# A change to a kernel

A Trainium2 kernel in raw Bass. Each change is traced through the code before it is run; then its result is given, and at the end why.

## The inputs

From the reference program:

~~~python
D_MODEL = 1024
BATCH = 1
SEQ = 512
DEPTH = 1
N_META = 16
GRID_W = 64
Q_BLOCK = 128
HEAD_DIM = 64
ROPE_THETA = 10000.0
EPS = 1e-6
A_HEADS = 8
A_KV_HEADS = 2
A_GROUP = A_HEADS // A_KV_HEADS
A_WIDTH = A_HEADS * HEAD_DIM
A_KV_WIDTH = A_KV_HEADS * HEAD_DIM
B_HEADS = 4
B_VDIM = 2 * HEAD_DIM
B_WIDTH = B_HEADS * B_VDIM
MIX_WIDTH = A_WIDTH + B_WIDTH
IN_WIDTH = A_WIDTH + 2 * A_KV_WIDTH + 3 * B_WIDTH
D_FF = -(-8 * D_MODEL // (3 * 256)) * 256
MLA_HEADS = 8
MLA_Q_RANK = 384
MLA_KV_RANK = 256
MLA_NOPE_DIM = 64
MLA_ROPE_DIM = 32
MLA_V_DIM = 64
MLA_QK_DIM = MLA_NOPE_DIM + MLA_ROPE_DIM
FOX_HEADS = 8
FOX_HEAD_DIM = 64
FOX_WIDTH = FOX_HEADS * FOX_HEAD_DIM
MIX_WIDTH_2 = MLA_HEADS * MLA_V_DIM + FOX_WIDTH
BLOCK_Q = 128
IN_SPLITS = (MLA_Q_RANK, MLA_KV_RANK, MLA_ROPE_DIM, FOX_WIDTH, FOX_WIDTH, FOX_WIDTH, FOX_HEADS)
IN_WIDTH_2 = sum(IN_SPLITS)
PEER_HEADS = 8
N_KEYS = 128
N_EXPERTS = N_KEYS * N_KEYS
PEER_QDIM = 256
PEER_HALF = PEER_QDIM // 2
def setup_inputs(seed=0):
    out = dict(first_inputs(seed))
    for name, value in second_inputs(seed + 1).items():
        if name != "x":
            out[name + "_2"] = value
    return out
def setup_inputs(seed=0):
    import zlib
    import numpy as np
    out = dict(_drawn_inputs(seed))
    spreads = {}
    factors = {'a_q_norm_g': 8.0,
     'a_k_norm_g': 8.0,
     'b_lambda_k1': 8.0,
     'b_lambda_q2': 8.0,
     'b_ada_2': 7.54,
     'norm1_g_2': 8.0,
     'mla_qa_g_2': 8.0,
     'mla_kva_g_2': 8.0,
     'w_uq_2': 2.899,
     'mla_q_g_2': 8.0,
     'mla_k_g_2': 8.0,
     'fox_q_g_2': 8.0,
     'fox_k_g_2': 8.0,
     'norm2_g_2': 8.0}
    for name, (base, spread) in spreads.items():
        noise = np.random.default_rng([zlib.crc32(name.encode()), seed]).standard_normal(out[name].shape)
        drawn = base * np.exp(spread * noise) if base else spread * noise
        out[name] = __import__('jax').numpy.asarray(drawn.astype(out[name].dtype))
    for name, factor in factors.items():
        out[name] = (out[name] * factor).astype(out[name].dtype)
    return out
~~~

## The kernel

This version passes the check below. Parts that the changes do not touch are left out, as marked.

~~~python
from contextlib import ExitStack
import numpy as np
import concourse.bass as bass
from concourse import mybir
ALU = mybir.AluOpType
ACT = mybir.ActivationFunctionType
F32 = mybir.dt.float32
F32R = mybir.dt.float32r
I32 = mybir.dt.int32
U32 = mybir.dt.uint32
AX = mybir.AxisListType
P = 128
D = 1024
KD = D // P
# ... lines 15 to 21 left out
HD = 64
SCALE = HD ** -0.5
LAM_INIT = 0.2
MLA_QK = 96
MLA_SCALE = MLA_QK ** -0.5
QR, KVR = 384, 256
LAT = 680
HEADS2 = 16
PH, TOPK, NKEYS = 8, 16, 128
SLOTS = PH * TOPK
DT = T - 1
DN = DT * P
# ... lines 34 to 41 stand in the diff
UR, VR, GB, RW = 3, 3, 4, 3
NCAND = 16 + 15 * 8
FIRST_ROW, LAST_ROW = 4, NE - AHEAD
LOW = -3.0e38
MASK = -(2.0 ** 100)
CH = 2048
# ... lines 48 to 55 left out
WR = 6
C_G1, C_GF, C_N1, C_N2, C_BADA, C_QA, C_KVA, NCOL = 0, 8, 16, 24, 32, 80, 83, 85
K_ID, K_TRIU, K_MASK, K_ONES, K_IOTA, K_FREQ, NCONST = 0, 128, 256, 384, 512, 528, 544
RA_ROPE, RA_SUB, RA_LAM, NRA = 0, 512, 640, 896
# ... lines 60 to 66 left out
def build(nc, wst, wada, x_in, meta_in, cols_in, rowsa_in, rowsb_in, rope_in, const_in, pos_in,
          subk_in, peer_u, peer_v, out):
    ctx = ExitStack()
    with ctx:
        def sb(name, shape, dt=F32):
            return ctx.enter_context(nc.sbuf_tensor(name, shape, dt))
        def sem(name):
            return ctx.enter_context(nc.semaphore(name))
        def cut(arena, at, *dims):
            n = int(np.prod(dims))
            v = arena[:, at:at + n]
            if len(dims) == 2:
                return v.rearrange("p (a b) -> p a b", a=dims[0])
            if len(dims) == 3:
                return v.rearrange("p (a b c) -> p a b c", a=dims[0], b=dims[1])
            return v
# ... lines 83 to 86 left out
        ps = ctx.enter_context(nc.psum_tensor("ps", [P, 8, 512], F32))
        x = sb("x", [P, T, D])
        big_at = -(-nc.sbuf_base // 32) * 32
        big = sb("big", [P, WR * CH + 4224])
        r2 = sb("r2", [P, 17312])
        r2_at = big_at + 4 * (WR * CH + 4224)
# ... lines 93 to 97 left out
        rowsa = sb("rowsa", [P, NRA - 512])
# ... lines 99 to 106 left out
        ident = const[:, K_ID:K_ID + P]
# ... lines 108 to 112 left out
        ring = cut(big, 0, WR, CH)
        hT = cut(big, WR * CH, KD, KEYS)
# ... lines 115 to 145 left out
        def halves(name, byte, n):
            return nc.alloc_sbuf_tensor_at(name, [P, n], F32R, offset=byte)
        w_hi_f = halves("w_hi", r2_at + 4 * 8192, 2 * CH)
        w_lo_f = halves("w_lo", big_at, WR * CH)
        h_hi_f = halves("h_hi", big_at + 4 * WR * CH, KD * KEYS)
        h_lo_f = halves("h_lo", r2_at + 4 * 13216, KD * 512)
        mid_f = halves("mid", r2_at + 4 * 4096, 2 * CH)
        mid_hi, mid_lo = cut(mid_f, 0, 2, CH), cut(mid_f, 0, KD, 512)
        a_hi_f = halves("a_hi", big_at + 4 * WR * CH, 2 * D)
        a_lo_f = halves("a_lo", big_at + 4 * (WR * CH + 2 * D), 2 * D)
        a_hi, a_lo = cut(a_hi_f, 0, 2, 2, 512), cut(a_lo_f, 0, 2, 2, 512)
        h2_lo_f = halves("h2_lo", r2_at, KD * 512)
        w2_hi_f = halves("w2_hi", big_at + 4 * (WR * CH + 4224 + 17312), 2 * CH)
        h2_lo, w2_hi = cut(h2_lo_f, 0, KD, 512), cut(w2_hi_f, 0, 2, CH)
        o2_hi = cut(h2_lo_f, 0, 2, CH)
        h2_full = cut(r2, 0, KD, 512)
        w_hi, w_lo = cut(w_hi_f, 0, 2, CH), cut(w_lo_f, 0, WR, CH)
# ... lines 163 to 171 left out
        qktok = [[cut(r2, at, 8, MLA_QK), cut(r2, at + 768, 8, MLA_QK)] for at in (12960, 14496)]
# ... lines 173 to 177 left out
        latn = cut(big, WR * CH, 640)
        latT = cut(big, WR * CH + 640, 2, 5 * P)
        msq = cut(big, WR * CH + 1920, 2, 8, MLA_QK)
        rp = cut(big, WR * CH + 3456, 4, 8, 16)
        pair_r = cut(halves("pair_r", big_at + 4 * (WR * CH + 3968), 2 * P), 0, 2, P)
        prob2 = cut(big, WR * CH, 4, 512)
        probT2 = cut(big, WR * CH + 2048, 2, 512)
# ... lines 185 to 198 left out
        keys = cut(r1, 10720, NKEYS)
        r1_at = big_at + 4 * (WR * CH + 4224 + 17312)
        hd_hi = cut(halves("hd_hi", r1_at + 4 * 4096, KD * DN), 0, KD, DN)
        hd_lo = cut(halves("hd_lo", r1_at + 4 * (4096 + KD * DN), KD * DN), 0, KD, DN)
        uraw = cut(r2, 9216, UR, D)
        uT_hi = cut(halves("uT_hi", r2_at + 4 * (9216 + UR * D), D), 0, 2, KD // 2, P)
        uT_lo = cut(halves("uT_lo", r2_at + 4 * (10240 + UR * D), D), 0, 2, KD // 2, P)
        x_flat = x.rearrange("p t d -> p (t d)")
        act_ring = ([x_flat[:, DN * s:DN * s + DN] for s in range(INX)]
                    + [r2[:, DN * (AHEAD - 1 - s):DN * (AHEAD - s)] for s in range(INX, AHEAD)])
# ... lines 209 to 212 left out
        topi = cut(r2, 14912, T, 2 * SLOTS).bitcast(U32)
        besti = cut(r2, 15936, T, SLOTS).bitcast(U32)
        gate = cut(r2, 16448, T, SLOTS)
        gst = cut(r2, 16960, 2, T * PH)
        stage = [cut(big, NKEYS * HT * b, NKEYS, HT) for b in range(2)]
        one = [[cut(r1, CHUNK * P * (2 * b + a), CHUNK, P) for a in range(2)] for b in range(4)]
        slotT = [gates[:, 0, 0:384], gates[:, 0, 384:768], r1[:, 10240:10624]]
        xback = [cut(big, 8192 + D * i, D) for i in range(T)]
# ... lines 221 to 227 stand in the diff
        w_of = cut(big, 4096, 2, DN)
        ew_lo = cut(halves("ew_lo", big_at + 4 * 4096, 2 * DN), 0, 2, DN)
        ew_hi = cut(halves("ew_hi", big_at + 4 * (4096 + 2 * DN), 2 * DN), 0, 2, DN)
        v_hi = cut(halves("v_hi", big_at + 4 * 5632, 2 * D), 0, 2, D)
        vraw = cut(r1, 0, VR, D)
        v_lo = cut(halves("v_lo", r1_at, VR * D), 0, VR, D)
# ... lines 234 to 239 stand in the diff
        topf3 = cut(r1, 3392, 2, TOPK)
        wrap3 = cut(r1, 3424, TOPK)
        e3 = cut(r1, 3440, 2, TOPK)
        expf = cut(r1, 3472, TOPK)
        idx = cut(r1, 3488, SLOTS).bitcast(U32)
        dots = cut(r1, 3616, SLOTS)
        wts = cut(r1, 3744, SLOTS)
        u_by_key, v_by_key = (w.rearrange("(a b) d -> a b d", b=NKEYS) for w in (peer_u, peer_v))
        xd = nc.dram_tensor("xd", (T, P, D), F32).ap()
        gd = nc.dram_tensor("gd", (2 * DT, P, NKEYS * HT), F32).ap()
        x_in_s = [sem(f"x_in{t}") for t in range(5)]
        const_in_s, rope_in_s, rowsb_in_s = sem("const_in_s"), sem("rope_in_s"), sem("rowsb_in_s")
# ... lines 252 to 258 stand in the diff
        s_ready, max_ready, exp_done, comb_done, pt_ready, pta_done, ptb_done, av_ready, o_done = (
            sem(n) for n in ("s_ready", "max_ready", "exp_done", "comb_done", "pt_ready", "pta_done",
                             "ptb_done", "av_ready", "o_done"))
        once_act, once_dve = sem("once_act"), sem("once_dve")
        LAM_EXP, C_EXP, LOG, SINES = 1, 2, 3, 4
        LAM_SUMS, LOGITS, LOG_GATES, ANGLES, GATE_SUMS = 1, 2, 3, 4, 5
# ... lines 265 to 279 left out
            sem(n) for n in ("la_rms", "la_n", "la_tr", "la_T", "la_acc", "la_ev"))
        mq_red, mq_rms, mq_tok, mq_tr, mq_ev = (sem(n) for n in ("mq_red", "mq_rms", "mq_tok", "mq_tr", "mq_ev"))
        s2_ready, max2, exp2, pt2, pt2_done, av2, o2_done = (
            sem(n) for n in ("s2_ready", "max2", "exp2", "pt2", "pt2_done", "av2", "o2_done"))
        h2_tr, h2_ev, qp_acc, qp_ev, sk_acc, sk_ev = (
# ... lines 285 to 291 stand in the diff
        v_load = [sem(f"v_load{i}") for i in range(VR)]
        keys_acc, u_tr, u_hi_done, u_lo_done, v_hi_done, v_lo_done = (
            sem(n) for n in ("keys_acc", "u_tr", "u_hi_done", "u_lo_done", "v_hi_done", "v_lo_done"))
        a_acc, a_ready, w_done, ew_hi_done, ew_lo_done, v_acc = (
            sem(n) for n in ("a_acc", "a_ready", "w_done", "ew_hi_done", "ew_lo_done", "v_acc"))
        u_in = [sem(f"u_in{i}") for i in range(RW)]
        v_in = [sem(f"v_in{i}") for i in range(RW)]
        top3, gate3, idx_ready, dots_done, gelu_done, u_row, v_row = (
# ... lines 300 to 305 stand in the diff
        def chunk(eng, c):
            eng.wait_ge(w_load[c % WR], 16 * (c // WR + 1))
        def high_of(c):
            if c < W_GU:
                return (mid_hi if c < W_OUT + 2 else w2_hi)[:, (c - W_OUT) % 2, :]
# ... lines 311 to 330 left out
        for d in range(SLOTS):
# ... lines 332 to 334 left out
        rows3 += [(1, n) for n in range(SLOTS - 24, SLOTS)]
# ... lines 336 to 344 left out
            if n >= 2:
                for q in range(4):
                    eng.wait_ge(g_out[n % 2][q], 16 * (n // 2))
        def gates_out(eng, q):
            for b in range(2):
# ... lines 350 to 355 stand in the diff
        @block.sync
        def _(sp):
            for t in range(T):
                sp.dma_start(x[:, t, :], x_in[t]).then_inc(x_in_s[t], 16)
            for c in range(WR):
                sp.dma_start(ring[:, c, :], wst[c]).then_inc(w_load[c], 16)
            whole = (NCHUNK - WR) // WR
            with sp.Fori(0, whole) as i:
                for c in range(WR):
                    sp.wait_ge(w_used, i * WR + (c + 1))
                    sp.dma_start(ring[:, c, :], wst[bass.ds(i * WR + (WR + c), 1), :, :].rearrange("a p n -> p (a n)")
                                 ).then_inc(w_load[c], 16)
            for c in range(WR * (whole + 1), NCHUNK):
                sp.wait_ge(w_used, c - WR + 1)
                sp.dma_start(ring[:, c % WR, :], wst[c]).then_inc(w_load[c % WR], 16)
            def load_u(j):
                if j >= UR:
                    sp.wait_ge(u_tr, 2 * (j - UR) + 2)
                sp.dma_start(uraw[:, j % UR, :], u_by_key[:, j, :]).then_inc(u_load[j % UR], 16)
# ... lines 375 to 386 left out
            for j in range(UR):
# ... lines 388 to 391 left out
            for j in range(UR, AHEAD):
                load_u(j)
            sp.wait_ge(g_acc, DT * NCH)
            for i in range(VR):
                load_v(i)
            load_u(AHEAD)
            for b in range(2):
                load_gates(b)
            for j in range(AHEAD + 1, AHEAD + UR):
                load_u(j)
            for i in range(NE):
                if i + AHEAD + UR < NE:
                    load_u(i + AHEAD + UR)
# ... lines 405 to 408 left out
                if i == LAST_ROW + 4:
                    sp.wait_ge(u_row, SLOTS)
                    sp.wait_ge(v_row, SLOTS)
# ... lines 412 to 415 left out
            sp.dma_start(out[DT], xback[DT]).then_inc(y_out, 16)
            for t in range(DT):
# ... lines 418 to 421 left out
        def _(pool):
            pool.memset(qz, 0.0).then_inc(setup_pool, 1)
            def split(c):
                chunk(pool, c)
                pool.tensor_copy(high_of(c), ring[:, c % WR, :]).then_inc(w_hi_done, 1)
                pool.wait_ge(w_hi_done, split_no(c))
                pool.tensor_tensor(w_lo[:, c % WR, :], ring[:, c % WR, :], high_of(c).bitcast(F32),
# ... lines 429 to 449 left out
            pool.drain().then_inc(setup_pool, 1)
# ... lines 451 to 462 left out
            for t in range(1, DT):
# ... lines 464 to 466 left out
            for kind, n in rows3:
                rows, got, done, table = ((urows, u_in, u_row, peer_u), (vrows, v_in, v_row, peer_v))[kind]
                if kind == 0 and n % TOPK == 0:
                    pool.wait_ge(idx_ready, n // TOPK + 1)
                if n >= RW:
                    pool.wait_ge(done, n - RW + 1)
# ... lines 473 to 475 left out
        def _(act):
# ... lines 477 to 481 left out
            act.dma_start(rowsa[:], rowsa_in[:, 512:NRA].broadcast_to([P, NRA - 512])).then_inc(rope_in_s, 16)
            act.dma_start(rowsb[:], rowsb_in[:, D:NRB].broadcast_to([P, NRB - D])).then_inc(rowsb_in_s, 16)
            act.dma_start(pos[:], pos_in).then_inc(rowsb_in_s, 16)
            def norm(layer, tiles, junk):
                for t in tiles:
                    o, n = ln_base[layer] + t, rows_of(t)
                    if layer == 0:
                        act.wait_ge(x_in_s[t], 16)
                        if t == 0:
                            act.wait_ge(setup_dve, 1)
# ... lines 492 to 498 left out
                    act.activation(junk[0:n, t % 2, :], src, ACT.Square, scale=1 / 32, bias=zero[0:n, :],
# ... lines 500 to 510 left out
            def pj_evac(j):
# ... lines 512 to 514 left out
                if j == 0:
                    act.wait_ge(setup_pool, 1)
                b = ps[:, j % 4, 0:256].rearrange("p (c n) -> p c n", c=2)
                if n in (0, 1, 3, 4):
                    h = 4 * n if n < 2 else 8 + 4 * (n - 3)
                    act.activation(qz[0:64, h:h + 4:2, s:s + P], b[0:64], ACT.Copy)
                    act.activation(qz[64:P, h + 1:h + 4:2, s:s + P], b[64:P], ACT.Copy).then_inc(pj_ev, 1)
                elif n == 2:
                    act.activation(kTa[:, :, s:s + r], b[:, :, 0:r], ACT.Copy).then_inc(pj_ev, 1)
                else:
                    act.activation(kTb[:, 2 * (n - 5):2 * (n - 5) + 2, s:s + r], b[:, :, 0:r],
                                   ACT.Copy).then_inc(pj_ev, 1)
# ... lines 527 to 549 left out
            def high_part(c):
# ... lines 551 to 553 left out
                act.activation(high_of(c), ring[:, c % WR, :], ACT.Copy).then_inc(w_hi_done, 1)
# ... lines 555 to 562 left out
            def prob_evac(p):
# ... lines 564 to 566 left out
                act.activation(probT[:, p % 2, 0:512], ps[:, 4 + p % 2, :], ACT.Copy).then_inc(pta_done, 1)
# ... lines 568 to 574 left out
            for t in range(T):
                act.wait_ge(sub_sq, t + 1)
                act.activation(ost[:, 1, 4 * t:4 * t + 4], ost[:, 0, 4 * t:4 * t + 4], ACT.Sqrt,
                               bias=eps[:], scale=1 / 128).then_inc(sub_rms, 1)
            def mix_and_norm(first, layer, junk):
                for t in range(T + 1):
                    if t < T:
                        act.wait_ge(mixt_tr, first + t + 1)
                        act.activation(h_hi[:, :, t * P:(t + 1) * P],
                                       ps[:, 0:2, :].rearrange("p a (b n) -> p (a b) n", n=P),
                                       ACT.Copy).then_inc(mixt_ev, 1)
# ... lines 586 to 592 left out
            def high_act(g):
                if g >= 2:
                    act.wait_ge(w_used, W_DOWN + g - 1)
                act.activation(a_hi[:, g % 2], aT[:, 2 * g:2 * g + 2, :], ACT.Copy).then_inc(a_hi_done, 1)
# ... lines 597 to 599 left out
            act.activation(ctmp, crow, ACT.Exp, scale=-1.0, bias=zero[:]).then_inc(once_act, 1)
            for f in range(NF):
# ... lines 602 to 608 left out
                for g in range(2):
                    if f == gate_at[g] + 1:
                        act.wait_ge(gate_acc, g + 1)
                        act.activation(gates[:, g, :].rearrange("p (a b) -> p a b", a=2),
                                       ps[:, 4 + 2 * g:6 + 2 * g, :], ACT.Copy).then_inc(gate_ev, 1)
# ... lines 614 to 624 left out
            def fx_evac(k):
# ... lines 626 to 629 left out
                act.activation(dst[:, h:h + 4, t * P:(t + 1) * P],
                               ps[:, k % 4, :].rearrange("p (a n) -> p a n", a=4), ACT.Copy).then_inc(fx_ev, 1)
            def latent_squares(t):
                for i, (at, n) in enumerate(((0, QR), (QR, KVR))):
                    act.drain()
                    act.activation(lat_junk[:, 0:n], lat[:, t, at:at + n], ACT.Square, scale=n ** -0.5, bias=zero[:],
# ... lines 636 to 639 left out
            for j in range(9 * T):
# ... lines 641 to 646 left out
                if n < 3:
                    first = 256 * ((n + 2) % 3)
                    w = min(256, LAT - first)
                    act.activation(lat[:, t, first:first + w], b[:, 0:w], ACT.Copy)
                elif n < 7:
# ... lines 652 to 655 left out
                    act.activation(fsq, b, ACT.Square, scale=1 / 8, bias=zero[:])
                    act.activation(fraw[:, k % 2, :], b, ACT.Copy)
                else:
                    act.activation(v_fox[:, t, 256 * (n - 7):256 * (n - 6)], b, ACT.Copy)
# ... lines 660 to 675 left out
            act.activation(pair_r[:, 0, :], ident, ACT.Copy)
            act.activation(pair_r[:, 1, :], maskt, ACT.Copy)
            def latent_evac(t):
                for g in range(4):
                    dst = qT_mla if g < 2 else kT_mla
                    act.wait_ge(mq_tr, 4 * t + g + 1)
                    act.activation(dst[0:MLA_QK, 4 * (g % 2):4 * (g % 2) + 4, t * P:(t + 1) * P],
                                   ps[0:MLA_QK, 6 + g % 2, :].rearrange("p (a n) -> p a n", a=4),
                                   ACT.Copy).then_inc(mq_ev, 1)
            for t in range(T):
# ... lines 686 to 695 left out
                act.activation(qtok, ps[:, 2:4, 0:384].rearrange("p a (b n) -> p a b n", n=MLA_QK), ACT.Copy)
                kv = ps[:, 4:6, :].rearrange("p a (b n) -> p (a b) n", n=P)
                act.activation(ktok[:, :, 0:64], kv[:, :, 0:64], ACT.Copy)
                act.activation(v_mla[:, t, :].rearrange("p (h n) -> p h n", h=8), kv[:, :, 64:P], ACT.Copy)
                act.activation(ktok[:, :, 64:96], each(lat[:, t, 640:672], 8), ACT.Copy)
# ... lines 701 to 707 left out
                act.activation(mst[:, 1, t, :], mst[:, 0, t, :], ACT.Sqrt, bias=eps[:],
                               scale=1 / MLA_QK).then_inc(mq_rms, 1)
            latent_evac(T - 1)
            for i in range(T * HEADS2 + 1):
                if i < T * HEADS2:
# ... lines 713 to 716 left out
                    act.activation(prob2[:, i % 4, 0:(t + 1) * P], ps[:, i % 2, 0:(t + 1) * P], ACT.Exp,
                                   scale=MLA_SCALE if h < 8 else SCALE, bias=sst2[:, 1, i:i + 1],
                                   accum_out=sst2[:, 2, i:i + 1])
                    act.drain().then_inc(exp2, 1)
                if i >= 1:
# ... lines 722 to 726 left out
                    act.activation(probT2[:, u % 2, 0:n], ps[:, 2 + u % 2, 0:n], ACT.Copy).then_inc(pt2_done, 1)
            mix_and_norm(T, 3, xn4)
            act.wait_ge(h2_tr, 1)
            act.activation(h2.rearrange("p (a b) -> p a b", a=2), ps[:, 4:6, :], ACT.Copy).then_inc(h2_ev, 1)
            def u_high(s):
                act.wait_ge(u_tr, s + 1)
                if s >= 2:
                    act.wait_ge(a_acc, s - 1)
                act.activation(uT_hi[:, s % 2], ps[:, in_bank(s), :].rearrange("p (k n) -> p k n", k=KD // 2), ACT.Copy
                               ).then_inc(u_hi_done, 1)
            def v_high(i):
# ... lines 738 to 740 left out
                act.activation(v_hi[:, i % 2, :], vraw[:, i % VR, :], ACT.Copy).then_inc(v_hi_done, 1)
            def w_high(i):
                act.wait_ge(w_done, i + 1)
                if i >= 2:
                    act.wait_ge(v_acc, i - 1)
                act.activation(ew_hi[:, i % 2, :], w_of[:, i % 2, :], ACT.Copy).then_inc(ew_hi_done, 1)
            def gelu(j):
# ... lines 748 to 755 stand in the diff
                    if c >= 4:
                        act.wait_ge(sk_acc, c - 3)
                    act.activation(qpT[:, c % 4, :], ps[:, c % 4, :], ACT.Copy).then_inc(qp_ev, 1)
                if c >= 1:
                    act.wait_ge(sk_acc, c)
                    act.activation(scf[:, :, (c - 1) * P:c * P],
                                   ps[:, 4 + (c - 1) % 4, :].rearrange("p (t n) -> p t n", t=T),
                                   ACT.Copy).then_inc(sk_ev, 1)
# ... lines 764 to 785 stand in the diff
                    h, at = n * CHUNK // HT, n * CHUNK % HT
                    if at == 0:
# ... lines 788 to 794 stand in the diff
                        act.wait_ge(g_ev, n + 1)
# ... lines 796 to 809 stand in the diff
                act.wait_ge(top3, h + 1)
                g = gate[:, DT, TOPK * h:TOPK * h + TOPK]
                act.activation(g, g, ACT.Exp, bias=zero[:]).then_inc(gate3, 1)
            def gelu3(h):
                act.wait_ge(dots_done, h + 1)
                d = dots[:, TOPK * h:TOPK * h + TOPK]
                act.activation(d, d, ACT.Gelu_apprx_tanh, bias=zero[:]).then_inc(gelu_done, 1)
            for i in range(NE):
                s = 2 * (i + AHEAD)
                if i + AHEAD - 1 < NE:
                    gelu(i + AHEAD - 1)
                if s + 1 < 2 * NE:
                    u_high(s + 1)
# ... lines 823 to 825 left out
                if s + 2 < 2 * NE:
                    u_high(s + 2)
# ... lines 828 to 833 left out
        def _(v):
            v.memset(zero[:], 0.0)
            v.memset(eps[:], EPS)
            v.drain().then_inc(setup_dve, 1)
            def norm(layer, tiles, buf):
# ... lines 839 to 846 left out
                def evac(t):
# ... lines 848 to 862 left out
                    at = slice(t * P, t * P + n)
                    full, high, low = (h_full if layer == 1 else h2_full)[:, :, at], h_hi[:, :, at], (h_lo if layer == 1 else h2_lo)[:, :, at]
# ... lines 865 to 933 left out
            lq = rowsa[:, RA_LAM - 512:RA_LAM - 256].rearrange("p (a d) -> p a d", a=4)
# ... lines 935 to 944 left out
            def low_part(c):
                v.wait_ge(w_hi_done, split_no(c))
                v.tensor_tensor(w_lo[:, c % WR, :], ring[:, c % WR, :], high_of(c).bitcast(F32),
                                ALU.subtract).then_inc(w_lo_done, 1)
            def mixed_low(first, t, low):
                v.wait_ge(mixt_ev, first + t + 1)
                at = slice(t * P, (t + 1) * P)
                v.tensor_tensor(low[:, :, at], ps[:, 0:2, :].rearrange("p a (b n) -> p (a b) n", n=P),
                                h_hi[:, :, at].bitcast(F32), ALU.subtract).then_inc(mixt_lo, 1)
# ... lines 954 to 976 left out
            def head_out(i):
# ... lines 978 to 984 left out
                else:
                    at = 512 + P * h
# ... lines 987 to 1006 left out
            for t in range(T):
# ... lines 1008 to 1015 left out
                v.scalar_tensor_tensor(out=o, in0=o, scalar=1.0 - LAM_INIT,
                                       in1=each(rowsa[:, 0:P], 4), op0=ALU.mult, op1=ALU.mult).then_inc(mix_ready, 1)
# ... lines 1018 to 1047 left out
            for f in range(NF):
# ... lines 1049 to 1058 left out
                for g in range(2):
                    if f == gate_at[g] - 1:
                        scale = mod[:, 24 * g + KD:24 * g + 2 * KD]
# ... lines 1062 to 1070 left out
            for t in range(T):
                for half in range(2):
                    v.wait_ge(down_acc, 2 * t + half + 1)
                    xs = x[:, t, 512 * half:512 * half + 512]
                    v.tensor_tensor(xs, xs, ps[:, 2 * t + half, :], ALU.add).then_inc(down_add, 1)
# ... lines 1076 to 1128 left out
            v.wait_ge(setup_pool, 2)
            for k in range(17):
# ... lines 1131 to 1137 left out
                if k >= 1:
# ... lines 1139 to 1154 left out
                    at = HD if isk else HD + 1
# ... lines 1156 to 1244 left out
            for t in range(DT):
# ... lines 1246 to 1292 left out
            def rank_hot(a):
                v.tensor_tensor(hot[:, a], over(ranks[:, a, :], TOPK), each(iota, SLOTS), ALU.is_equal)
                return v.drain()
            def tile_ranks(t):
                v.tensor_copy(topf.rearrange("p a s -> p (a s)"), topi[:, t, :])
                pair_ranks(besti[:, t, :], rank_bits, ranks, wrap)
# ... lines 1299 to 1319 left out
            def u_low(s):
                v.wait_ge(u_hi_done, s + 1)
                v.tensor_tensor(uT_lo[:, s % 2], ps[:, in_bank(s), :].rearrange("p (k n) -> p k n", k=KD // 2),
                                uT_hi[:, s % 2].bitcast(F32), ALU.subtract).then_inc(u_lo_done, 1)
# ... lines 1324 to 1327 left out
            def w_mul(i):
# ... lines 1329 to 1331 left out
                v.wait_ge(a_ready, i + 1)
                if i >= 2:
                    v.wait_ge(v_acc, i - 1)
                v.tensor_tensor(w_of[:, i % 2, :].rearrange("p (t n) -> p t n", t=2 * DT), gring[:, b % 2, :, HT * (i % GB):HT * (i % GB) + HT],
                                act_ring[i % AHEAD].rearrange("p (t n) -> p t n", t=2 * DT), ALU.mult).then_inc(w_done, 1)
            def w_low(i):
# ... lines 1338 to 1371 stand in the diff
                                    ALU.is_equal)
                    for k in range(CHUNK):
                        at = CHUNK * c + k
                        mk = v.tensor_scalar(one[n % 4][1][:, k, :], keys, slotT[t][:, P + at:P + at + 1],
                                             slotT[t][:, 2 * P + at:2 * P + at + 1], ALU.is_equal, ALU.mult)
                    mk.then_inc(one_ready, 1)
                    if t < DT - 1 and c == 2:
# ... lines 1379 to 1390 stand in the diff
            w_low(0)
            def picks3(h):
                for a in range(2):
                    v.tensor_copy(topf3[:, a, :], topi[:, DT, SLOTS * a + TOPK * h:SLOTS * a + TOPK * h + TOPK])
                pair_ranks(besti[:, DT, TOPK * h:TOPK * h + TOPK], bits3, ranks3, wrap3)
# ... lines 1396 to 1402 left out
                v.scalar_tensor_tensor(out=expf, in0=e3[:, 0, :], scalar=float(NKEYS), in1=e3[:, 1, :], op0=ALU.mult, op1=ALU.add)
                v.drain()
                v.tensor_copy(idx[:, TOPK * h:TOPK * h + TOPK], expf).then_inc(idx_ready, 1)
            def weights3(h):
                at = slice(TOPK * h, TOPK * h + TOPK)
                s = DT * PH + h
                v.wait_ge(gate3, h + 1)
                v.tensor_reduce(gst[:, 0, s:s + 1], gate[:, DT, at], AX.X, ALU.add)
# ... lines 1411 to 1414 left out
                v.scalar_tensor_tensor(out=wts[:, at], in0=dots[:, at], scalar=gst[:, 1, s:s + 1], in1=gate[:, DT, at],
                                       op0=ALU.mult, op1=ALU.mult)
                v.drain()
            def dot_row(n):
                v.wait_ge(u_in[n % RW], 16 * (n // RW + 1))
                v.tensor_tensor_reduce(out=urows[n % RW], in0=urows[n % RW], in1=h2, scale=1.0, scalar=0.0, op0=ALU.mult,
# ... lines 1421 to 1436 left out
            def finish3():
# ... lines 1438 to 1443 left out
                v.tensor_tensor(xback[DT], xback[DT], yacc[:, 0, :], ALU.add).then_inc(y_ready, 1)
# ... lines 1445 to 1448 left out
            for i in range(NE):
                s = 2 * (i + AHEAD)
# ... lines 1451 to 1453 left out
                if s + 1 < 2 * NE:
                    u_low(s + 1)
# ... lines 1456 to 1460 left out
                if s + 2 < 2 * NE:
                    u_low(s + 2)
                for n in todo[1:]:
                    row3(n)
                for h, part in tops_at(i):
                    if part == 0:
                        key_tops(DT, h)
                        v.drain()
                    elif part == 1:
                        pair_tops(DT, h).then_inc(top3, 1)
# ... lines 1471 to 1476 left out
            for t in range(DT):
# ... lines 1478 to 1483 left out
        def _(pe):
            pe.wait_ge(const_in_s, 32)
            def norm(layer, tiles, buf):
                for t in tiles:
# ... lines 1488 to 1497 left out
                    for k in range(KD):
                        mm = pe.transpose(ps[:, b + k // 4, P * (k % 4):P * (k % 4) + n],
                                          buf[0:n, t % 2, P * k:P * k + P], ident[0:n, 0:n])
                    mm.then_inc(ln_tr, 1)
            norm(0, range(T + 1), xn)
            def linear(c, t, bank, r=P, w=256):
                wt = ring[:, c % WR, :].rearrange("p (k n) -> p k n", k=KD)
# ... lines 1505 to 1508 left out
            def pj_transposes(j):
# ... lines 1510 to 1514 left out
                for c in range(2):
                    mm = pe.transpose(ps[:, j % 4, P * c:P * c + r], tok[0:r, j % 3, P * c:P * c + P], ident[0:r, 0:r])
# ... lines 1517 to 1540 left out
            def prob_transposes(i):
# ... lines 1542 to 1550 left out
                for k in range(T):
                    pe.transpose(ps[:, 4 + i % 2, P * k:P * k + P], pr[:, P * k:P * k + P], ident)
                mm = pe.transpose(ps[0:META, 6 + i % 2, 0:P], pr[:, 512:KEYS], ident)
# ... lines 1554 to 1610 left out
            for f in range(NF):
# ... lines 1612 to 1614 left out
                w_parts = [w.rearrange("p (k u n) -> p k u n", k=KD, u=2)
                           for w in (high_of(W_GU + f), w_lo[:, (W_GU + f) % WR, :])]
# ... lines 1617 to 1623 left out
                if f in gate_at:
                    g = gate_at.index(f)
                    pe.wait_ge(gbc_ready, g + 1)
                    for k in range(KD):
                        mm = pe.matmul(ps[:, 4 + 2 * g + k // 4, P * (k % 4):P * (k % 4) + P], gbc[:, k, :], ident,
# ... lines 1629 to 1632 left out
            for f in range(NF):
# ... lines 1634 to 1636 left out
                w_parts = [w.rearrange("p (j n) -> p j n", j=2) for w in (high_of(c), w_lo[:, c % WR, :])]
                for t in range(T):
                    for half in range(2):
                        for i, (w, a) in enumerate(passes(w_parts, (a_hi[:, g % 2], a_lo[:, g % 2]))):
                            mm = pe.matmul(ps[:, 2 * t + half, :], a[:, f % 2, t * P:(t + 1) * P],
                                           w[:, f % 2, 512 * half:512 * half + 512],
# ... lines 1643 to 1648 left out
            def fx_transposes(k):
# ... lines 1650 to 1653 left out
                for c in range(4):
                    mm = pe.transpose(ps[:, k % 4, P * c:P * c + P], buf[:, c, :], ident)
# ... lines 1656 to 1683 left out
            uq = [ring[:, (W_LAT + k // 2) % WR, 768 * (k % 2):768 * (k % 2) + 768] for k in range(3)]
            ukv = ring[:, (W_LAT + 2) % WR, :].rearrange("p (k n) -> p k n", k=2)
            pe.wait_ge(fx_ev, 16)
            pe.wait_ge(p2_ev, 9 * T)
            def latent_out(t):
                for g in range(4):
# ... lines 1690 to 1693 left out
                    for c in range(4):
                        mm = pe.transpose(ps[0:MLA_QK, 6 + g % 2, P * c:P * c + P], buf[:, 4 * (g % 2) + c, :], ident)
                    mm.then_inc(mq_tr, 1)
            for t in range(T):
                pe.wait_ge(la_n, t + 1)
                for k in range(5):
                    bank, at = (0, P * k) if k < 3 else (1, P * (k - 3))
                    mm = pe.transpose(ps[:, bank, at:at + P], latn[:, P * k:P * k + P], ident)
# ... lines 1702 to 1706 left out
                for half in range(2):
                    for k in range(3):
                        pe.matmul(ps[:, 2 + half, 0:384], lT[:, k, :], uq[k][:, 384 * half:384 * half + 384],
                                  start=(k == 0), stop=(k == 2))
                for half in range(2):
                    for k in range(2):
                        mm = pe.matmul(ps[:, 4 + half, :], lT[:, 3 + k, :], ukv[:, k, 512 * half:512 * half + 512],
# ... lines 1714 to 1721 left out
            for i in range(NU + 2):
# ... lines 1723 to 1732 left out
                if 1 <= i <= NU:
# ... lines 1734 to 1737 left out
                    for k in range(u // HEADS2 + 1):
                        mm = pe.transpose(ps[:, 2 + u % 2, P * k:P * k + P], prob2[:, u % 4, P * k:P * k + P], ident)
# ... lines 1740 to 1754 left out
            for k in range(KD):
                mm = pe.transpose(ps[:, 4 + k // 4, P * (k % 4):P * (k % 4) + P], hT[:, k, DT * P:T * P], ident)
            mm.then_inc(h2_tr, 1)
            pe.wait_ge(subk_in_s, 16)
            for c in range(17):
                if c < 16:
# ... lines 1761 to 1764 left out
                    wt = ring[:, w % WR, :].rearrange("p (k n) -> p k n", k=KD)
# ... lines 1766 to 1768 left out
                    mm.then_inc(qp_acc, 1)
# ... lines 1770 to 1781 left out
            def u_transposes(s):
                if s >= 2 * NE:
                    return
                j, half = s // 2, s % 2
                if half == 0:
                    pe.wait_ge(u_load[j % UR], 16 * (j // UR + 1))
# ... lines 1788 to 1811 stand in the diff
                for t in tiles:
                    for half in range(2):
                        for n, (vv, w) in enumerate(passes((v_hi[:, i % 2], v_lo[:, i % VR]), (ew_hi[:, i % 2], ew_lo[:, i % 2]))):
                            mm = pe.matmul(ps[:, 2 + 2 * t + half, :], w[:, P * t:P * t + P], vv[:, 512 * half:512 * half + 512],
                                           start=(i == 0 and n == 0), stop=(i == NE - 1 and n == 2))
                if tiles[-1] == DT - 1:
                    mm.then_inc(v_acc, 1)
            def slot_transposes(t):
                pe.wait_ge(picks_ready, t + 1)
                if t >= 1:
                    pe.wait_ge(slot_ready, t)
                for k, src in enumerate((picks[t][:, 0, :], picks[t][:, 1, :], gate[:, t, :])):
                    mm = pe.transpose(ps[:, 2, P * k:P * k + P], src, ident)
                mm.then_inc(slot_tr, 1)
            pe.wait_ge(qp_ev, 16)
            pe.wait_ge(sk_ev, 16)
# ... lines 1828 to 1854 stand in the diff
                    u_transposes(s + 1)
                    experts_out(i, [0])
                    hidden(s)
                    u_transposes(s + 2)
                    experts_out(i, [1, 2])
                    hidden(s + 1)
                else:
                    experts_out(i, [0, 1, 2])
def _chunks(w, np):
    k, n = w.shape
    w = np.pad(w, ((0, 0), (0, -n % 256)))
    return w.reshape(k // P, P, -1, 256).transpose(2, 1, 0, 3).reshape(-1, P, CH)
def kernel(**inputs):
# ... lines 1868 to 1873 left out
    gu = _np.stack([g["w_gate"][0], g["w_up"][0]]).reshape(2, KD, P, NF, P).transpose(3, 2, 1, 0, 4).reshape(NF, P, CH)
    down = g["w_down"][0].reshape(NF // 2, 2, P, D).transpose(0, 2, 1, 3).reshape(NF // 2, P, CH)
# ... lines 1876 to 1879 left out
    uq01 = _np.pad(_np.concatenate([uq[0], uq[1]], axis=1), ((0, 0), (0, CH - 1536)))
    uq2 = _np.pad(uq[2], ((0, 0), (0, CH - 768)))
    ukv = g["w_ukv_2"].reshape(2, P, D).transpose(1, 0, 2).reshape(P, CH)
# ... lines 1883 to 1893 left out
    rowsa = _np.concatenate([*gains, g["b_subln_g"][0], g["b_lambda_q1"][0], g["b_lambda_k1"][0], g["b_lambda_q2"][0],
# ... lines 1895 to 1917 left out
    arrays = {
        "wst": wst, "wada": wada, "x_in": g["x"].reshape(T, P, D), "meta_in": g["meta_tokens"], "cols_in": cols,
        "rowsa_in": rowsa, "rowsb_in": rowsb, "rope_in": rope, "const_in": const,
        "pos_in": g["positions_2"].reshape(T, P).T,
        "subk_in": g["sub_keys_2"].reshape(16, NKEYS, P).transpose(2, 0, 1).reshape(P, CH),
# ... lines 1923 to 1932 left out
~~~

## The check

Each version is built for the chip and then run in the instruction-level simulator with its race detector on. The run must end, and the outputs must be finite and agree with the reference within bounds. A version can fail by a data race, a semaphore race, a deadlock, NaN or inf, wrong values, a read of memory that it has not written, or a refusal by the build. The simulator fills memory that was never written with NaN and refuses most reads of bytes that still belong to an earlier tile.

## Change 1, to the kernel above

~~~diff
--- before.py
+++ after.py
@@ -34,8 +34,8 @@
 NE = NKEYS
 AHEAD = 26
 INX = 10
-FIRST = 11
-EVERY = 8
+FIRST = 9
+LAST = AHEAD - 3
 HT = P // 2
 CHUNK = 4
 NCH = P // CHUNK
@@ -221,7 +221,7 @@
         hot = cut(r2, 0, 2, SLOTS, TOPK)
         rank_bits = cut(r2, 14368, 2, SLOTS).bitcast(U32)
         ranks = cut(r2, 14624, 2, SLOTS)
-        wrap = cut(big, NKEYS * P, SLOTS)
+        wrap = rowsa[:, 0:SLOTS]
         topf = cut(r1, 11104, 2, SLOTS)
         picks = [v.rearrange("p (a s) -> p a s", a=2) for v in (gates[:, 0, 768:1024], r1[:, 10848:11104], rowsb[:, 0:256])]
         gring = cut(big, 0, 2, 2 * DT, GB * HT)
@@ -234,6 +234,7 @@
         urows = [cut(big, 8192 + D * i, D) for i in range(RW)]
         vrows = [cut(big, 8192 + D * (RW + i), D) for i in range(RW)]
         yacc = cut(big, 8192 + 2 * RW * D, 2, D)
+        minus = halves("minus", big_at + 4 * (WR * CH + 4096), P)[:]
         hot3 = cut(r1, 3072, TOPK, 16)
         ranks3 = cut(r1, 3328, 2, TOPK)
         bits3 = cut(r1, 3360, 2, TOPK).bitcast(U32)
@@ -252,7 +253,7 @@
         crow_in_s, subk_in_s = sem("crow_in_s"), sem("subk_in_s")
         w_load = [sem(f"w_load{i}") for i in range(WR)]
         w_used = sem("w_used")
-        setup_pool, setup_dve, rope_ready = sem("setup_pool"), sem("setup_dve"), sem("rope_ready")
+        setup_pool, setup_dve = sem("setup_pool"), sem("setup_dve")
         ln_rms, ln_xn, ln_tr, ln_hT = sem("ln_rms"), sem("ln_xn"), sem("ln_tr"), sem("ln_hT")
         pj_acc, pj_raw, pj_red, pj_rms, pj_tok, pj_tr, pj_ev = (
             sem(n) for n in ("pj_acc", "pj_raw", "pj_red", "pj_rms", "pj_tok", "pj_tr", "pj_ev"))
@@ -285,7 +286,7 @@
             sem(n) for n in ("h2_tr", "h2_ev", "qp_acc", "qp_ev", "sk_acc", "sk_ev"))
         hd_ready, top_done, gate_exp, picks_ready, slot_tr, slot_ready = (
             sem(n) for n in ("hd_ready", "top_done", "gate_exp", "picks_ready", "slot_tr", "slot_ready"))
-        keys_equal, one_ready, g_acc, g_ev = (sem(n) for n in ("keys_equal", "one_ready", "g_acc", "g_ev"))
+        one_ready, g_acc, g_ev = (sem(n) for n in ("one_ready", "g_acc", "g_ev"))
         g_out = [[sem(f"g_out{b}{q}") for q in range(4)] for b in range(2)]
         g_in = [sem(f"g_in{i}") for i in range(2)]
         u_load = [sem(f"u_load{i}") for i in range(UR)]
@@ -300,6 +301,7 @@
             sem(n) for n in ("top3", "gate3", "idx_ready", "dots_done", "gelu_done", "u_row", "v_row"))
         y_ready, y_out, x_out, x_back = sem("y_ready"), sem("y_out"), sem("x_out"), sem("x_back")
         ranks_ready, hot_ready = sem("ranks_ready"), sem("hot_ready")
+        minus_ready, u_less = sem("minus_ready"), sem("u_less")
         pj_jobs = [(n, t) for n in range(9) for t in range(T + (n in (2, 5, 6, 7, 8)))]
         QK = sum(n < 7 for n, _ in pj_jobs)
         ln_base = [0, 5, 9, 13]
@@ -350,6 +352,12 @@
                 eng.wait_ge(g_out[b][q], 16 * DT)
         def in_bank(s):
             return 3 if s % 2 and s < 2 * AHEAD else 1
+        def acc_bank(j):
+            return 4 if j % 2 == 0 and j < AHEAD else 0
+        HALVES = 2 * (LAST - FIRST)
+        def halves_after(n):
+            done = [2 * FIRST + HALVES * m // (DT * NCH) for m in (n, n + 1)]
+            return range(done[0], done[1])
         def each_pick(a):
             return topf[:, a, :].rearrange("p (h r) -> p h r", h=PH).unsqueeze(2).broadcast_to([P, PH, TOPK, TOPK])
         block = ctx.enter_context(nc.Block())
@@ -748,8 +756,14 @@
                 act.wait_ge(a_acc, 2 * j + 2)
                 if j >= AHEAD:
                     act.wait_ge(w_done, j - AHEAD + 1)
-                act.activation(act_ring[j % AHEAD], ps[:, 0, 0:DN], ACT.Gelu_apprx_tanh,
+                act.activation(act_ring[j % AHEAD], ps[:, acc_bank(j), 0:DN], ACT.Gelu_apprx_tanh,
                                bias=zero[:]).then_inc(a_ready, 1)
+            def u_rest(s):
+                act.wait_ge(u_less, s + 1)
+                if s >= 2:
+                    act.wait_ge(a_acc, s - 1)
+                act.activation(uT_lo[:, s % 2], ps[:, in_bank(s), :].rearrange("p (k n) -> p k n", k=KD // 2), ACT.Copy
+                               ).then_inc(u_lo_done, 1)
             for c in range(17):
                 if c < 16:
                     act.wait_ge(qp_acc, c + 1)
@@ -764,22 +778,28 @@
             def slots_evac(t):
                 act.wait_ge(slot_tr, t + 1)
                 act.activation(slotT[t], ps[:, 2, 0:384], ACT.Copy).then_inc(slot_ready, 1)
-            def hidden_evac(j):
-                u_high(2 * j + 1)
-                u_high(2 * j + 2)
-                gelu(j)
+            def half_evac(s):
+                if s + 1 < 2 * AHEAD:
+                    u_rest(s + 1)
+                if s % 2 and s < 2 * AHEAD - 1:
+                    gelu(s // 2)
+                if s + 2 <= 2 * AHEAD:
+                    u_high(s + 2)
             def gate_exps(t):
                 act.wait_ge(top_done, 8 * DT - DT + t + 1)
                 act.activation(gate[:, t, :], gate[:, t, :], ACT.Exp, bias=zero[:]).then_inc(gate_exp, 1)
+            act.wait_ge(qp_acc, 16)
+            act.activation(minus, ident, ACT.Copy, scale=-1.0).then_inc(minus_ready, 1)
             act.wait_ge(x_out, 16 * T)
             u_high(0)
-            for j in range(9):
-                hidden_evac(j)
-                if j in (5, 6, 7):
-                    gate_exps(j - 5)
-            slots_evac(0)
-            for j in range(9, FIRST):
-                hidden_evac(j)
+            u_high(1)
+            u_rest(0)
+            for s in range(2 * FIRST):
+                half_evac(s)
+                if s in (11, 13, 15):
+                    gate_exps((s - 11) // 2)
+                if s == 15:
+                    slots_evac(0)
             for t in range(DT):
                 for c in range(NCH):
                     n = t * NCH + c
@@ -788,7 +808,7 @@
                         stage_free(act, h)
                     act.wait_ge(g_acc, n + 1)
                     act.activation(stage[h % 2][:, :, at:at + CHUNK].rearrange("p e t -> p t e"),
-                                   ps[:, 4 + n % 4, :].rearrange("p (t e) -> p t e", t=CHUNK), ACT.Copy).then_inc(g_ev, 1)
+                                   ps[:, 5 + n % 3, :].rearrange("p (t e) -> p t e", t=CHUNK), ACT.Copy).then_inc(g_ev, 1)
                     if t < DT - 1 and c == 16:
                         slots_evac(t + 1)
                     if at + CHUNK == HT:
@@ -796,14 +816,10 @@
                         for q in range(4):
                             act.dma_start(gd[h][:, 32 * HT * q:32 * HT * q + 32 * HT],
                                           stage[h % 2][:, 32 * q:32 * q + 32, :].rearrange("p e t -> p (e t)")).then_inc(g_out[h % 2][q], 16)
-                    if n % EVERY == EVERY - 1:
-                        hidden_evac(FIRST + n // EVERY)
-            for j in range(FIRST + DT * NCH // EVERY, AHEAD):
-                if j < AHEAD - 1:
-                    hidden_evac(j)
-                else:
-                    u_high(2 * j + 1)
-                    u_high(2 * j + 2)
+                    for s in halves_after(n):
+                        half_evac(s)
+            for s in range(2 * LAST, 2 * AHEAD):
+                half_evac(s)
             w_high(0)
             v_high(0)
             def gate_exp3(h):
@@ -1338,34 +1354,21 @@
                 v.wait_ge(ew_hi_done, i + 1)
                 v.tensor_tensor(ew_lo[:, i % 2, :], w_of[:, i % 2, :], ew_hi[:, i % 2, :].bitcast(F32),
                                 ALU.subtract).then_inc(ew_lo_done, 1)
-            def hidden_low(steps):
-                for j in steps:
-                    u_low(2 * j + 1)
-                    u_low(2 * j + 2)
             for h in range(PH):
                 v.wait_ge(sk_ev, 2 * h + 2)
                 for t in range(DT):
                     key_tops(t, h)
                     v.drain()
                     pair_tops(t, h).then_inc(top_done, 1)
-                    u = DT * h + t - 16
-                    if u == 0:
-                        u_low(0)
-                    if u >= 0:
-                        hidden_low([u])
             tile_ranks(0)
-            hidden_low([8])
             v.wait_ge(keys_acc, 1)
             v.tensor_scalar(keys, ps[:, 2, 0:NKEYS], 1.0, None, ALU.subtract)
             v.drain()
             tile_picks(0)
-            hidden_low([9])
             for t in range(DT):
                 v.wait_ge(slot_ready, t + 1)
                 for c in range(NCH):
                     n = t * NCH + c
-                    if n == 3:
-                        hidden_low([10])
                     if n >= 4:
                         v.wait_ge(g_acc, n - 3)
                     v.tensor_tensor(one[n % 4][0], each(keys, CHUNK), over(slotT[t][:, CHUNK * c:CHUNK * c + CHUNK], NKEYS),
@@ -1379,12 +1382,7 @@
                         tile_ranks(t + 1)
                     if t < DT - 1 and c == 6:
                         tile_picks(t + 1)
-                    j = FIRST + n // EVERY - 1
-                    if n > EVERY and n % EVERY == 1:
-                        u_low(2 * j + 1)
-                    if n > EVERY and n % EVERY == 2:
-                        u_low(2 * j + 2)
-            hidden_low(range(FIRST + DT * NCH // EVERY - 1, AHEAD))
+            u_low(2 * AHEAD)
             gates_out(v, 1)
             w_mul(0)
             v_low(0)
@@ -1788,24 +1786,36 @@
                 before = s - 2 if s <= 2 * AHEAD else s - 1
                 if before >= 0:
                     pe.wait_ge(u_lo_done, before + 1)
+                alone = s >= 2 * AHEAD
                 for k in range(KD // 2):
                     at = P * (KD // 2 * half + k)
-                    mm = pe.transpose(ps[:, in_bank(s), P * k:P * k + P], uraw[:, j % UR, at:at + P], ident)
+                    mm = pe.matmul(ps[:, in_bank(s), P * k:P * k + P], uraw[:, j % UR, at:at + P], ident, is_transpose=True,
+                                   start=(k == 0 or alone), stop=(k == KD // 2 - 1 or alone))
                 mm.then_inc(u_tr, 1)
-            def hidden(s):
+            def hidden(s, ks=range(KD // 2)):
                 j, half = s // 2, s % 2
-                pe.wait_ge(u_lo_done, s + 1)
-                if half == 0 and j:
-                    pe.wait_ge(a_ready, j)
-                for k in range(KD // 2):
+                if ks[0] == 0:
+                    pe.wait_ge(u_lo_done, s + 1)
+                    free = j if j >= AHEAD else j - 1
+                    if half == 0 and free > 0:
+                        pe.wait_ge(a_ready, free)
+                for k in ks:
                     for i, (w, h) in enumerate(passes((uT_hi[:, s % 2], uT_lo[:, s % 2]), (hd_hi, hd_lo))):
-                        mm = pe.matmul(ps[:, 0, 0:DN], w[:, k, :], h[:, KD // 2 * half + k, :],
+                        mm = pe.matmul(ps[:, acc_bank(j), 0:DN], w[:, k, :], h[:, KD // 2 * half + k, :],
                                        start=(half == 0 and k == 0 and i == 0), stop=(half == 1 and k == KD // 2 - 1 and i == 2))
-                mm.then_inc(a_acc, 1)
-            def experts_in(j):
-                for half in range(2):
-                    u_transposes(2 * j + half + 1)
-                    hidden(2 * j + half)
+                if ks[-1] == KD // 2 - 1:
+                    mm.then_inc(a_acc, 1)
+            def u_rest(s):
+                pe.wait_ge(u_hi_done, s + 1)
+                pe.matmul(ps[:, in_bank(s), :], minus, uT_hi[:, s % 2].rearrange("p k n -> p (k n)"),
+                          start=False, stop=True, skip_group_check=True).then_inc(u_less, 1)
+            def half_in(s):
+                hidden(s, range(KD // 4))
+                if s + 1 < 2 * AHEAD:
+                    u_rest(s + 1)
+                hidden(s, range(KD // 4, KD // 2))
+                if s + 2 <= 2 * AHEAD:
+                    u_transposes(s + 2)
             def experts_out(i, tiles):
                 pe.wait_ge(v_lo_done, i + 1)
                 pe.wait_ge(ew_lo_done, i + 1)
@@ -1828,27 +1838,30 @@
             pe.wait_ge(hd_ready, DT)
             pe.matmul(ps[:, 2, 0:NKEYS], ones, triu, start=True, stop=True).then_inc(keys_acc, 1)
             u_transposes(0)
-            for j in range(9):
-                experts_in(j)
-            slot_transposes(0)
-            for j in range(9, FIRST):
-                experts_in(j)
+            u_transposes(1)
+            pe.wait_ge(minus_ready, 1)
+            u_rest(0)
+            for s in range(2 * FIRST):
+                half_in(s)
+                if s == 15:
+                    slot_transposes(0)
             for t in range(DT):
                 for c in range(NCH):
                     n = t * NCH + c
                     pe.wait_ge(one_ready, n + 1)
-                    if n >= 4:
-                        pe.wait_ge(g_ev, n - 3)
+                    if n >= 3:
+                        pe.wait_ge(g_ev, n - 2)
                     for k in range(CHUNK):
-                        mm = pe.matmul(ps[:, 4 + n % 4, P * k:P * k + P], one[n % 4][0][:, k, :], one[n % 4][1][:, k, :],
+                        mm = pe.matmul(ps[:, 5 + n % 3, P * k:P * k + P], one[n % 4][0][:, k, :], one[n % 4][1][:, k, :],
                                        start=True, stop=True)
                     mm.then_inc(g_acc, 1)
                     if t < DT - 1 and c == 16:
                         slot_transposes(t + 1)
-                    if n % EVERY == EVERY - 1:
-                        experts_in(FIRST + n // EVERY)
-            for j in range(FIRST + DT * NCH // EVERY, AHEAD):
-                experts_in(j)
+                    for s in halves_after(n):
+                        half_in(s)
+            for s in range(2 * LAST, 2 * AHEAD):
+                half_in(s)
+            pe.wait_ge(a_ready, AHEAD - 1)
             for i in range(NE):
                 s = 2 * (i + AHEAD)
                 if i + AHEAD < NE:
~~~

### Trace

1. Hunks in order.
   - Constants: FIRST 9, LAST 23, EVERY gone.
   - `wrap` moves from `big` 16384 to `rowsa[:, 0:128]`.
   - New F32R buffer `minus` at `big` element 12288+4096 = 16384, 128 long.
   - `rope_ready` and `keys_equal` go; `minus_ready` and `u_less` come.
   - `acc_bank`, `HALVES` and `halves_after` are added.
   - ACT: `gelu` reads `acc_bank(j)`; `u_rest` writes `uT_lo`; `half_evac` replaces `hidden_evac`; `minus` is written; counting banks become `5 + n % 3`.
   - DVE: `hidden_low` is removed and only `u_low(52)` stays before the main loop.
   - PE: the transposes of a half form one group, a `minus` matmul is added, `hidden` is split, and the g_ev wait moves to n >= 3. A wait a_ready >= 25 precedes the main loop.

2. Schedule. DT = 3, NCH = 32, so 96 counting steps, and HALVES = 28. `halves_after(0)` = range(18, 18). At n=3, 28*4//96 = 1 gives s=18. At n=47, 28*48//96 = 14 gives s=31. At n=95 the end is 46. The tail runs 46..51. Each s in 0..51 appears once, on PE and on ACT alike.

3. Is `minus` placed over live bytes? It covers the end of `hT`/`h_hi`: row k=7 starts at 7*528 = 3696, so element 4096 is column 400. ACT writes after `act.wait_ge(qp_acc, 16)`. The h2 transposes of columns 384:512 precede the projections on PE, whose matmuls complete in order. The `hd` split needs only columns 0:384, as DN = 384, which end at 4080. Later users: `stage` ends at 16384, `yacc` ends at 8192+6144+2048 = 16384, and `wrap` has left. No overlap.

4. Does `wrap` in `rowsa` destroy gains? `rowsa[:, 0:P]` is read by DVE in the first layer's `scalar_tensor_tensor`, and the lambda rows start at 128. The printed ranks code runs on DVE much later in the same stream, with `v.drain()` calls between. The body of `pair_ranks` is left out; the shape is unchanged.

5. Does the subtraction in PSUM accumulate? For s < 52, k=0 has start true and clears the whole bank's bits; k=1..3 land on clear bits and overwrite. The Trainium skill (PSUM page) says fp32 transposes set the bits, unlike 2-byte ones. `u_rest` with `start=False` therefore adds -I * uT_hi to u, giving u - hi on all 512 columns. The operands are both F32R, and the `hi` values are already rounded. The move is 512 columns, one bank. ACT copies the result into F32R `uT_lo`, as DVE's subtraction did. For s >= 52 `alone` gives every transpose its own start, and DVE subtracts.

6. Does the matmul race ACT on the bank? PE `u_rest(s)` waits u_hi_done >= s+1, so ACT has read. ACT `u_rest(s)` waits u_less >= s+1. `u_transposes(s+2)` waits u_lo_done >= s+1. All three touches of banks 1 and 3 alternate under waits.

7. Slot reuse of `uT_hi`/`uT_lo`. ACT waits a_acc >= s-1 in both `u_high` and `u_rest`, so `hidden(s-2)` has finished. `hidden(s-2)` is issued after PE's `u_rest(s-2)`, so that read of `uT_hi` is over too.

8. Can the new chain deadlock? Start: PE transposes 0 and 1; ACT high(0), high(1), then waits u_less 1; PE has `minus_ready` and issues rest(0). In `half_in(0)`, `hidden(0)` needs u_lo_done 1, given by rest(0). PE rest(1) needs u_hi_done 2, already given. ACT `half_evac(0)`: rest(1), then high(2) after a_acc 1 and u_tr 3, both from `half_in(0)`. Middle, s=20: the PE rest(21) needs high(21), in `half_evac(19)` after gelu(9), which needs a_acc 20 from `half_in(19)`. No edge points forward. End: `half_in(50)` transposes 52. Its row 26 is loaded after g_acc 96, already past. `half_evac(51)` does nothing, and gelu(25) is issued at main i=0.

9. Hidden banks. j even below 26 uses bank 4, the others bank 0. Starting j waits a_ready >= j-1, meaning gelu(j-2), the previous user of that bank. At j=25 (bank 0), a_ready 24 covers gelu(23). At j=26 `free` is 26, covering gelu(25). Bank 4's old score data is covered by `pe.wait_ge(sk_ev, 16)`. `experts_out` writes banks 2..7; a_ready >= 25 covers gelu(24) on bank 4, and u_lo_done 52, awaited by `hidden(51)`, covers bank 3.

10. Counting banks. Step n uses 5+n%3, last used by n-3, whose evacuation is g_ev n-2; that is the wait. The `one` ring stays at four with g_acc >= n-3.

11. u_lo_done now has two incrementing engines. ACT rest(51) is issued in `half_evac(50)` before high(52). DVE `u_low(52)` waits u_hi_done 53, which high(52) gives, so ACT's 52 increments precede DVE's first; ACT is strict FIFO. A wait for 52 cannot be met by DVE's increment.

12. Does an earlier gelu overwrite `hot` (r2 0..4096)? Slot j >= 10 starts at 384*(25-j); j=15 covers 3840..4224 and is the first to overlap. It is written in `half_evac(31)` at n=47, after g_acc 48, which needs DVE's one_ready 48. DVE issued `tile_picks(2)` at n=38. Ordered. Slots below 10 lie in `x`, after x_out.

13. `uT_lo` (r2 13312..14336) is now first written by ACT, while DVE's top-k work can still run. Does that work use those bytes? The visible rank buffers begin at 14368. Lines 209 to 212 are left out; nothing printed puts scratch there.

14. Slots and gates. `gate_exps` at s = 11, 13, 15 need only DVE's top_done. `slots_evac(0)` follows `half_evac(15)`, and PE's `slot_transposes(0)` follows `half_in(15)`; DVE's own stream has no hidden half before picks 0, whose wait on `gate_exp` needs only `half_evac(11)` and what precedes it on ACT. At c=16 picks t+1 were issued at c=6. No cycle.

15. Weighing: no printed line shows a fault. The riskiest new access is the accumulating `minus` matmul into a bank ACT has just read; `pe.wait_ge(u_hi_done, s + 1)` and the single start at k=0 close it. What remains is the early `uT_lo` write beside unseen scratch, and the builder's view of a grouped transpose. The forecast is a pass.

Verdict before the run: it passes the check (chance of passing: 80 in 100).

### Result

The version passed the check. It also gave the right result on a Trainium2 chip.

## Why change 1 passed

A near version failed with a data race:

~~~text
RaceCondition: Single-core race (core 0)
WRITE(big) without proper synchronization with prior op READ(minus_67) which is PE instruction #5395, but this WRITE is only synchronized with PE instructions through #5276.
Prior Instruction I-19620 :  PE Matmult wait:S[u_hi_done]>=8 out=[dt.float32@ps_set+1536:[[4096, 128], [1, 512]]] in=[dt.float32r@uT_hi_61_set+512:[[1024, 128], [1, 512]], dt.float32r@minus_67_set:[[128, 128], [1, 128]]] start_tensor_calc=False stop_tensor_calc=True tile_size=(128, 128) tile_position=(0, 0)  update:S[u_less]++1
[cut]
~~~

From that version to this one:

~~~diff
--- before.py
+++ after.py
@@ -222,5 +222,5 @@
         rank_bits = cut(r2, 14368, 2, SLOTS).bitcast(U32)
         ranks = cut(r2, 14624, 2, SLOTS)
-        wrap = cut(big, NKEYS * P, SLOTS)
+        wrap = rowsa[:, 0:SLOTS]
         topf = cut(r1, 11104, 2, SLOTS)
         picks = [v.rearrange("p (a s) -> p a s", a=2) for v in (gates[:, 0, 768:1024], r1[:, 10848:11104], rowsb[:, 0:256])]
~~~

The risky place is the home of `minus`. `halves("minus", big_at + 4 * (WR * CH + 4096), P)` starts at element 12288+4096 = 16384 of `big` and is 128 long. The old `wrap = cut(big, NKEYS * P, SLOTS)` starts at 128*128 = 16384 and is 128 long too: the same bytes under two names.

PE reads `minus` in every `u_rest(s)`, s = 0 to 51. `tile_ranks` passes `wrap` to `pair_ranks` as scratch on DVE, once per tile in that stretch. No printed DVE wait before `tile_ranks(0)` follows any of those PE reads; the later calls come after waits on `slot_ready`, the last of them also on `g_acc`, which cover only the earlier part of them.

The near version differs only in that line. Its message names a WRITE of `big` against a READ of `minus` by a PE matmul waiting for `u_hi_done` >= 8, which is `u_rest(7)`; its output at 1536 is bank 3, the bank of an odd half. The writer is not named, but only `wrap` differs between the two versions, so the write goes through `wrap`, which printed code hands only to `pair_ranks`. For this read it is the call in `tile_ranks(0)`, as the later calls follow `slot_ready`, which comes after `half_in(15)`.

`wrap = rowsa[:, 0:SLOTS]` keeps this version right: those 128 columns hold the sub-layer gains, last read by printed code on DVE itself in the first layer, with `v.drain()` calls between that read and the ranks code, and the lambda rows begin at column 128. Before the change `minus` did not exist, so PE did not read those bytes during that stretch.

The deciding rule, that a write must be ordered after another engine's read of the same bytes, comes from the message; the overlap comes from the code.

The trace in hindsight. The forecast was right. Step 3 decided it: it placed `minus` at 16384, found `stage` and `yacc` ending there, and closed with "`wrap` has left". Step 4 checked the new home in `rowsa`. Step 15 named the accumulating matmul as the riskiest access, while the near version broke at the overlap closed in step 3. 

Steps 4 and 13 rested on left-out lines: the body of `pair_ranks`, and scratch near `uT_lo`. The pass settles both, and the builder's view of the grouped transpose; the right result on the chip supports the accumulation of step 5 there.

To carry over. When a change puts a new constant at a fixed offset in a shared arena and another engine reads it over a long stretch, list every view of those bytes, scratch views included, and check that none is written during that stretch.
